# A change to a kernel

A Trainium2 kernel in Tile. Each change is traced through the code before it is run; then its result is given, and at the end why.

## The inputs

From the reference program:

~~~python
D_MODEL = 1024
BATCH = 1
SEQ = 512
DEPTH = 2
N_MIXERS = 2
N_META = 16
EXPAND = 2
E_POOL = EXPAND * D_MODEL
POOL_WINDOWS = (2, 4, 8, 16)
N_POOL_GROUPS = len(POOL_WINDOWS)
POOL_GROUP_DIM = E_POOL // N_POOL_GROUPS
E_HGRN = EXPAND * D_MODEL
HGRN_HEAD_DIM = 128
N_HGRN_HEADS = E_HGRN // HGRN_HEAD_DIM
CHUNK = 64
PAD_FRONT = (-N_META) % CHUNK
N_POOL_LAYERS = (DEPTH + 1) // 2
N_HGRN_LAYERS = DEPTH // 2
EPS = 1e-6
DEPTH_2 = 1
MLA_HEADS = 8
MLA_Q_RANK = 384
MLA_KV_RANK = 256
MLA_NOPE_DIM = 64
MLA_ROPE_DIM = 32
MLA_V_DIM = 64
MLA_QK_DIM = MLA_NOPE_DIM + MLA_ROPE_DIM
FOX_HEADS = 8
FOX_HEAD_DIM = 64
FOX_WIDTH = FOX_HEADS * FOX_HEAD_DIM
MIX_WIDTH = MLA_HEADS * MLA_V_DIM + FOX_WIDTH
ROPE_THETA = 10000.0
BLOCK_Q = 128
IN_SPLITS = (MLA_Q_RANK, MLA_KV_RANK, MLA_ROPE_DIM, FOX_WIDTH, FOX_WIDTH, FOX_WIDTH, FOX_HEADS)
IN_WIDTH = sum(IN_SPLITS)
PEER_HEADS = 8
N_KEYS = 128
N_EXPERTS = N_KEYS * N_KEYS
PEER_QDIM = 256
PEER_HALF = PEER_QDIM // 2
def setup_inputs(seed=0):
    out = dict(first_inputs(seed))
    for name, value in second_inputs(seed + 1).items():
        if name != "x":
            out[name + "_2"] = value
    return out
def setup_inputs(seed=0):
    import zlib
    import numpy as np
    out = dict(_drawn_inputs(seed))
    spreads = {}
    factors = {'b_ada_2': 5.865,
     'norm1_g_2': 8.0,
     'mla_qa_g_2': 8.0,
     'mla_kva_g_2': 8.0,
     'mla_q_g_2': 8.0,
     'mla_k_g_2': 8.0,
     'fox_q_g_2': 8.0,
     'fox_k_g_2': 8.0,
     'norm2_g_2': 6.728}
    for name, (base, spread) in spreads.items():
        noise = np.random.default_rng([zlib.crc32(name.encode()), seed]).standard_normal(out[name].shape)
        drawn = base * np.exp(spread * noise) if base else spread * noise
        out[name] = __import__('jax').numpy.asarray(drawn.astype(out[name].dtype))
    for name, factor in factors.items():
        out[name] = (out[name] * factor).astype(out[name].dtype)
    return out
~~~

## The kernel

This version passes the check below. Parts that the changes do not touch are left out, as marked.

~~~python
from contextlib import ExitStack
import numpy as np
import concourse.bass as bass
import concourse.tile as tile
from concourse import mybir
from concourse._compat import with_exitstack
F32 = mybir.dt.float32
F32R = mybir.dt.float32r
BF = mybir.dt.bfloat16
I32 = mybir.dt.int32
U32 = mybir.dt.uint32
AF = mybir.ActivationFunctionType
ALU = mybir.AluOpType
AX = mybir.AxisListType
PSUM = bass.MemoryType.PSUM
D = 1024
KD = D // 128
T = 512
NM = 16
TT = T + NM
EPS = 1e-6
WINDOWS = (2, 4, 8, 16)
HG = 16
MG = 2
NSLAB = 18
VECS = dict(
    norm_w0=8, norm_w1=8, pool_scale=16, lb0=16, lb1=16, o_norm=16, final_w=8, c=8,
    b_ada=48, g1=8, g2=8, qa_g=3, kva_g=2,
)
VOFF = {}
# ... lines 31 to 34 left out
NVEC = _o
class K:
    pass
def pieces(n):
    return [(0, n - 256), (n - 256, n)]
def w_pools(s, ctx, raw, hl):
    if raw:
        s.wraw = ctx.enter_context(s.tc.tile_pool(name="wraw", reuse_waits="tile", bufs=raw))
    if hl:
        s.whl = ctx.enter_context(s.tc.tile_pool(name="whl", reuse_waits="tile", bufs=hl))
def fetch_w(s, src):
    raw = s.wraw.tile([128, 2048], F32, name="wraw")[:, :src.shape[-1]]
    s.nc.sync.dma_start(out=raw, in_=src)
    return raw
def split_w(s, raw, gran=1024):
    out = []
    for j in range(0, raw.shape[-1], gran):
        a = raw[:, j:j + gran]
        hi, lo = s.gran()
        s.nc.scalar.activation(hi[:, :gran], a, AF.Copy)
        split_lo(s, lo[:, :gran], a, hi[:, :gran])
        out.append((hi, lo))
    return out
def load_w(s, src, gran=1024):
    return split_w(s, fetch_w(s, src), gran)
def split_lo(s, lo, a, hi):
    s.nlo += 1
    eng = s.nc.gpsimd if s.lo_pool[s.nlo % len(s.lo_pool)] else s.nc.vector
    ins = eng.tensor_tensor(lo, a, hi.bitcast(F32), op=ALU.subtract)
    if eng is s.nc.gpsimd:
        s.last_pool = ins
def mm3(s, ps, wh, wl, xh, xl, start, stop):
    nc = s.nc
    nc.tensor.matmul(ps, wh, xh, start=start, stop=False)
    nc.tensor.matmul(ps, wh, xl, start=False, stop=False)
    nc.tensor.matmul(ps, wl, xh, start=False, stop=stop)
def add_sq(s, acc, x, k, pool, tag, bufs):
    nc = s.nc
    if k == 0:
        nc.scalar.activation(acc, x, AF.Square)
        return
    sq = pool.tile([128, x.shape[-1]], F32, name=tag, bufs=bufs)
    nc.scalar.activation(sq, x, AF.Square)
    nc.vector.tensor_tensor(acc, acc, sq, op=ALU.add)
def sum_sq(s, x, n, pool, tags, nk, bufs):
    acc = pool.tile([128, n], F32, name=tags[0])
    for k in range(nk):
        add_sq(s, acc, x[:, k, :], k, pool, tags[1 + k % (len(tags) - 1)], bufs)
    return acc
def token_chunks(n):
    out, t0 = [], 0
    if n % 128:
        out.append((0, n % 128))
        t0 = n % 128
    while t0 < n:
        out.append((t0, t0 + 128))
        t0 += 128
    return out
def bcast_rows(s, dst, r, chunks):
    nc = s.nc
    for g in range(0, len(chunks), 4):
        pb = s.ms.tile([128, 512], F32, name="ms")
        o = 0
        for c in range(g, min(g + 4, len(chunks))):
            a, b = chunks[c]
            nc.tensor.transpose(pb[:, o:o + b - a], r[:b - a, c:c + 1].to_broadcast([b - a, 128]), s.ident[:b - a, :b - a])
            o += b - a
        a0 = chunks[g][0]
        nc.scalar.activation(dst[:, a0:a0 + o], pb[:, :o], AF.Copy)
def rms_cols(s, acc, n, pool, nk=KD):
    nc = s.nc
    chunks = token_chunks(n)
    m = len(chunks)
    ps = s.ms.tile([128, 512], F32, name="ms")
    r = pool.tile([128, 8], F32, name="rms_r", bufs=1)
    nc.gpsimd.memset(r, 1.0)
    for c in reversed(range(m)):
        a, b = chunks[c]
        nc.tensor.matmul(ps[:b - a, c:c + 1], acc[:, a:b], s.ones[:, 0:1], start=True, stop=True)
    for c, (a, b) in enumerate(chunks):
        if c == 0 or c == 1 and chunks[0][1] < 128:
            w = 1 if b - a < 128 else m - c
            nc.vector.tensor_scalar(r[:b - a, c:c + w], ps[:b - a, c:c + w], 1.0 / (nk * 128), EPS, op0=ALU.mult, op1=ALU.add)
    nc.gpsimd.tensor_tensor(r[:, :m], r[:, :m], s.mhalf[:, :m], op=ALU.pow)
    return r, chunks
def rms_rows(s, x, n, dst, pool, nk=KD, tags=("ssq", "ssq_a", "ssq_b"), bufs=1):
    acc = sum_sq(s, x, n, pool, tags, nk, bufs)
    bcast_rows(s, dst, *rms_cols(s, acc, n, pool, nk))
def scaled_split(s, hi, lo, x, vec, nk=KD):
    for k in range(nk):
        split_k(s, hi[:, k, :], lo[:, k, :], x[:, k, :], vec[:, k:k + 1])
def split_k(s, hi, lo, x, col):
    s.nc.scalar.activation(hi, x, AF.Copy, scale=col)
    s.nc.vector.scalar_tensor_tensor(lo, x, col, hi.bitcast(F32), op0=ALU.mult, op1=ALU.subtract)
def mod_begin(s, p):
    nc = s.nc
    s.csil = p.tile([128, D], F32, name="csil")
    c = s.d["c_row"]
    nc.gpsimd.dma_start(out=s.csil, in_=bass.AP(tensor=c.tensor, offset=c.offset, ap=[[0, 128], [1, D]]))
    nc.scalar.activation(s.csil, s.csil, AF.Silu)
    s.mod_pool = p
def mod_part(s, j):
    nc = s.nc
    raw = s.mod_pool.tile([128, D], F32, name="mraw", bufs=2)
    nc.gpsimd.dma_start(out=raw, in_=s.d["w_ada"][j])
    return nc.vector.scalar_tensor_tensor(raw, raw, 1.0, s.csil, op0=ALU.mult, op1=ALU.mult, accum_out=s.mod[:, j:j + 1])
def mod_end(s):
    s.nc.vector.tensor_tensor(s.mod, s.mod, s.vec("b_ada"), op=ALU.add)
def rope_tables(s, p):
    nc = s.nc
    pos = p.tile([128, 4], I32, name="pos")
    nc.gpsimd.dma_start(out=pos, in_=s.d["pos"])
    pf = p.tile([128, 4], F32, name="posf")
    nc.vector.tensor_copy(pf, pos)
    inv = s.cc("invf").rearrange("p (o f) -> p o f", o=1).to_broadcast([128, 4, 16])
    a = p.tile([128, 4, 16], F32, name="ang")
    n = p.tile([128, 4, 16], F32, name="angn")
# ... lines 152 to 165 left out
def hn_tiles(s, ctx):
    ph = ctx.enter_context(s.tc.tile_pool(name="hn", reuse_waits="tile", bufs=1))
    hi = ph.tile([128, KD, TT], F32R, name="hn_hi")
    lo = ph.tile([128, KD, TT], F32R, name="hn_lo")
    return hi, lo, ph.tile([128, TT], F32, name="R")
def pool_layer(s):
    nc, tc, h = s.nc, s.tc, s.h
    with ExitStack() as ctx:
        hctx = ExitStack()
        hi, lo, R = hn_tiles(s, hctx)
        p = ctx.enter_context(tc.tile_pool(name="p1", reuse_waits="tile", bufs=1, side="right"))
        nw = s.vec("norm_w0")
        scaled_split(s, hi, lo, h, nw)
        pre = [load_w(s, s.d["pool_w_v"][0])]
        with tc.tile_pool(name="p1s", reuse_waits="tile", bufs=1, side="right") as ps_:
            rms_rows(s, h, TT, R, ps_)
        PADN = 16
        sa = p.tile([128, 4, PADN + TT], F32, name="sa")
        sb = p.tile([128, 4, PADN + TT], F32, name="sb")
        sc = p.tile([128, 4, PADN + TT], F32, name="sc")
        for z in (sa, sb, sc):
            nc.gpsimd.memset(z[:, :, 0:PADN], 0.0)
        uh = p.tile([128, 4, TT], F32R, name="uh")
        ul = p.tile([128, 4, TT], F32R, name="ul")
        sg = p.tile([128, 4, TT], F32, name="sg")
        state = {}
        mi = iter(range(48))
        def mods(ins, n=1):
            with tc.issue_after(ins.ins):
                for _ in range(n):
                    j = next(mi, None) if hasattr(s, "csil") else None
                    if j is not None:
                        mod_part(s, j)
        def proj(src, evac):
            for j in range(2):
                w = pre.pop() if pre else load_w(s, src[j])
                for mm in range(2):
                    m = 2 * j + mm
                    for a, b in pieces(TT):
                        ps = s.pj.tile([128, 512], F32, name="pj")
# ... lines 206 to 211 left out
        def v_stage(g):
            w = WINDOWS[g]
            def evac(m, a, b, ps):
                ins = nc.vector.tensor_tensor(sa[:, m, PADN + a:PADN + b], ps, R[:, a:b], op=ALU.mult)
                if b == TT:
                    ins = windows(m)
                return ins
            def windows(m):
# ... lines 220 to 227 left out
                u = p.tile([128, TT], F32, name="u", bufs=2)
# ... lines 229 to 232 left out
        def gate_stage(g):
            def evac(m, a, b, ps):
                x = p.tile([128, 272], F32, name="xg", bufs=2)[:, :b - a]
                ins = nc.vector.tensor_tensor(x, ps, R[:, a:b], op=ALU.mult)
                nc.scalar.activation(sg[:, m, a:b], x, AF.Silu)
                return ins
            proj([s.d["pool_w_gate"][2 * g + j] for j in range(2)], evac)
        def grp_stage(g):
            w = load_w(s, s.d["pool_w_grp"][g])
            yh = p.tile([128, 4, TT], F32R, name="yh", bufs=1)
            yl = p.tile([128, 4, TT], F32R, name="yl", bufs=1)
            for m in range(4):
                y = p.tile([128, TT], F32, name="y", bufs=2)
                for a, b in pieces(TT):
                    ps = s.pj.tile([128, 512], F32, name="pj")
# ... lines 248 to 256 left out
        def out_stage(g):
# ... lines 258 to 265 left out
            acc = p.tile([128, 272], F32, name="y", bufs=2)
            A, B = pieces(TT)
            def after(k, piece):
                if piece == 1:
                    x = h[:, k, A[0]:A[1]]
                    split_k(s, nhi[:, k, A[0]:A[1]], nlo[:, k, A[0]:A[1]], x, s.vec("norm_w1")[:, k:k + 1])
                    add_sq(s, acc, x, k, p, "u", 2)
            out_proj(s, srcs, yh, yl, 0, (A, B), by_piece=True, after=after)
            s.hn_r = rms_cols(s, acc, A[1] - A[0], s.const)
        G = len(WINDOWS)
        v_stage(0)
        pm = ctx.enter_context(tc.tile_pool(name="p1m", reuse_waits="tile", bufs=1, side="right"))
# ... lines 278 to 290 left out
def hgrn_layer(s):
    nc, tc, h = s.nc, s.tc, s.h
    with ExitStack() as ctx:
        hctx = s.hctx
        hi, lo, R = s.hn
        p = ctx.enter_context(tc.tile_pool(name="p2", reuse_waits="tile", bufs=1, side="right"))
        w2 = ctx.enter_context(tc.tile_pool(name="p2w", reuse_waits="tile", bufs=2, side="right"))
        A, B = pieces(TT)
# ... lines 299 to 301 left out
        acc = sum_sq(s, xb, B[1] - B[0], w2, ("k", "s1"), KD, 2)
        lb = p.tile([128, 6, 16], F32, name="lb")
# ... lines 304 to 317 left out
        for j in range(1):
            t4 = p.tile([128, 4, T], F32, name=f"pad{j}")
            nc.gpsimd.memset(t4, 0.0)
            pad.append(t4)
        cmask = p.tile([128, TT], F32, name="cmask")
# ... lines 323 to 331 left out
        def proj(w, j, lo_t, after=None):
            res = []
            rng = [(NM, TT)] if lo_t else pieces(TT)
            for a, b in rng:
                ps = s.pj.tile([128, 512], F32, name="pj")
# ... lines 337 to 343 left out
            return res
        def evac(dst, off, pss):
            for a, b, ps in pss:
                nc.vector.tensor_tensor(dst[:, a - off:b - off], ps, R[:, a:b], op=ALU.mult)
        wq = {}
        def load(hd, c):
            wq[hd, c] = load_w(s, s.d["hgrn_w"][hd, c] if hd < HG else s.d["hgrn_w_out"][2 * (HG // 4 - 2) + c])
        def stage_a1(hd):
# ... lines 352 to 356 left out
                def first():
                    bcast_rows(s, R[:, A[0]:A[1]], *rr[0])
                    rr[1] = rms_cols(s, acc, B[1] - B[0], p)
                after = [first, lambda: None, lambda: bcast_rows(s, R[:, B[0]:B[1]], *rr[1])]
            xf = p.tile([128, TT], F32, name="xf")
# ... lines 362 to 364 left out
            xq = p.tile([128, T], F32, name="xq")
            evac(xq, NM, pq)
            x["s1"] = w2.tile([128, TT], F32, name="s1")
            x["k"] = w2.tile([128, TT], F32, name="k")
            nc.scalar.activation(x["s1"], xf, AF.Sigmoid)
            nc.scalar.activation(x["k"], xf, AF.Sigmoid, scale=-1.0)
            x["q"] = w2.tile([128, T], F32, name="q")
            sq = p.tile([128, T], F32, name="sq")
# ... lines 373 to 376 left out
        def stage_a2(hd):
# ... lines 378 to 380 left out
            xi = p.tile([128, TT], F32, name="xi")
            evac(xi, 0, proj(wb, 0, False))
            xg = p.tile([128, T], F32, name="xq")
            evac(xg, NM, proj(wb, 1, True))
            x["V"] = w2.tile([128, 4, 128], F32, name="V")
            pv = s.ms.tile([128, 512], F32, name="ms")
# ... lines 387 to 389 left out
            x["xm"] = w2.tile([128, 16], F32, name="xm")
            nc.vector.tensor_copy(x["xm"], xi[:, 0:16])
            x["sg"] = w2.tile([128, T], F32, name="sg")
            sgm = p.tile([128, T], F32, name="sq")
            nc.scalar.activation(sgm, xg, AF.Sigmoid)
            nc.vector.scalar_tensor_tensor(x["sg"], xg, s.vec("o_norm")[:, hd:hd + 1], sgm, op0=ALU.mult, op1=ALU.mult)
        def blk(ap, B):
            return ap.rearrange("p (n b) -> p n b", b=B)
        def stage_b1(hd):
# ... lines 399 to 403 left out
            b = p.tile([128, TT], F32, name="b")
# ... lines 405 to 408 left out
            for B in (64, 32, 16, 8):
                d = w2.tile([128, T], F32, name="d")
# ... lines 411 to 416 left out
                if B >= 32:
                    Q = p.tile([128, n, B], F32, name=f"Q{B}")
                    Kx = p.tile([128, n, B], F32, name=f"K{B}")
# ... lines 420 to 427 left out
            d = w2.tile([128, T], F32, name="d")
            bv = blk(bt, 8)
            nc.gpsimd.tensor_tensor(blk(d, 8), bv, bv[:, :, 3:4].to_broadcast([128, T // 8, 8]), op=ALU.subtract)
            Qb = p.tile([128, T], F32, name="Qb")
            Kb = p.tile([128, T], F32, name="Kb")
# ... lines 433 to 436 left out
            eb = p.tile([128, T], F32, name="eb")
            nc.scalar.activation(eb, bt, AF.Exp)
            Qe = p.tile([128, T], F32, name="Qe")
            nc.vector.tensor_tensor(Qe, q, eb, op=ALU.mult)
            Ke = p.tile([128, TT], F32, name="Ke")
# ... lines 442 to 444 left out
            KN = NM + 384
            nc.scalar.activation(Ke[:, :KN], Ke[:, :KN], AF.Exp)
            nc.vector.tensor_tensor(Ke[:, :KN], Ke[:, :KN], k[:, :KN], op=ALU.mult)
            pk = s.ms.tile([128, 512], F32, name="ms")
# ... lines 449 to 451 left out
            KT = p.tile([128, 4, 128], F32, name="KT")
            nc.scalar.activation(KT[:, 0:3].rearrange("p a b -> p (a b)"), pk[:, :384], AF.Copy)
            nc.scalar.activation(KT[:NM, 3], pk[:NM, 384:], AF.Copy)
            pm = s.ms.tile([128, 512], F32, name="ms")
            nc.tensor.transpose(pm[:NM, :128], x["xm"], s.ident)
            M = p.tile([16, 128], F32, name="Mt")
            nc.scalar.activation(M, pm[:NM, :128], AF.Copy)
            S = p.tile([128, 4, 128], F32, name="S")
            pS = s.ms.tile([128, 512], F32, name="ms")
# ... lines 461 to 466 left out
            PT = p.tile([128, 4, 128], F32, name="PT")
            p8 = s.ms.tile([128, 512], F32, name="ms")
            pA = s.ms.tile([128, 512], F32, name="ms")
# ... lines 470 to 480 left out
            pB = s.ms.tile([128, 512], F32, name="ms")
# ... lines 482 to 487 left out
        def b2_start(hd):
            x = st[hd]
            V = x["V"]
            Qe, S, PT = x["b"]
            po = s.ms.tile([128, 512], F32, name="ms")
# ... lines 493 to 495 left out
            ss = w2.tile([128, 4], F32, name="ss")
            junk = p.tile([128, 128], F32, name="junk")
# ... lines 498 to 501 left out
            on = p.tile([128, 4, 128], F32, name="on")
            x["on"] = on
            nc.vector.tensor_tensor(on, po.rearrange("p (c e) -> p c e", c=4), ss.rearrange("p (c o) -> p c o", o=1).to_broadcast([128, 4, 128]), op=ALU.mult)
        def b2_end(hd):
            x = st.pop(hd)
            on = x["on"]
            pt = s.ms.tile([128, 512], F32, name="ms")
            for c in range(4):
                nc.tensor.transpose(pt[:, c * 128:(c + 1) * 128], on[:, c], s.ident)
            y = p.tile([128, T], F32, name="sq")
            nc.vector.tensor_tensor(y, pt, x["sg"], op=ALU.mult)
            grp, m = divmod(hd, 4)
            if m == 0:
                yh = p.tile([128, 4, T], F32R, name="yh", bufs=2)
                yl = p.tile([128, 4, T], F32R, name="yl", bufs=2)
# ... lines 517 to 520 left out
        def out(grp, rng=None, js=(0, 1)):
            out_proj(s, [(j, s.d["hgrn_w_out"][2 * grp + j]) for j in js], *ys[grp], NM, [rng or (0, T)], [wq.pop((HG, 0))] if (HG, 0) in wq else [])
        tails = []
        def out_tail(ks, a, b):
            yh, yl = ys[HG // 4 - 1]
            for j in range(2):
                for mm in range(4):
                    m = 4 * j + mm
                    ps = s.pj.tile([128, 512], F32, name="pj")[:, :b - a]
                    for k in ks:
                        wh, wl = tails[j][k // 2]
                        c0 = (k % 2) * 512 + mm * 128
                        mm3(s, ps, wh[:, c0:c0 + 128], wl[:, c0:c0 + 128], yh[:, k, a:b], yl[:, k, a:b], k == ks[0], k == ks[-1])
                    nc.vector.tensor_tensor(h[:, m, NM + a:NM + b], h[:, m, NM + a:NM + b], ps, op=ALU.add)
# ... lines 535 to 537 left out
        L = HG - 1
# ... lines 539 to 555 left out
        s.whl = ctx.enter_context(tc.tile_pool(name="p2t", reuse_waits="tile", bufs=4))
# ... lines 557 to 565 left out
        sq = [w2.tile([128, 2, T // 2], F32, name=n) for n in ("d", "d", "q", "q")]
# ... lines 567 to 570 left out
def out_proj(s, srcs, yh, yl, off, rngs, pre=None, by_piece=False, after=None):
    nc = s.nc
    def piece(w, m, a, b):
        ps = s.pj.tile([128, 512], F32, name="pj")
        for k in range(4):
            wh, wl = w[k // 2]
            c0 = (k % 2) * 512 + m % 4 * 128
            mm3(s, ps[:, :b - a], wh[:, c0:c0 + 128], wl[:, c0:c0 + 128], yh[:, k, a:b], yl[:, k, a:b], k == 0, k == 3)
        nc.vector.tensor_tensor(s.h[:, m, off + a:off + b], s.h[:, m, off + a:off + b], ps[:, :b - a], op=ALU.add)
# ... lines 580 to 592 left out
def bc(ap, shape, at):
    if at == 1:
        return ap.rearrange("p (o n) -> p o n", o=1).to_broadcast(shape)
    return ap.rearrange("p (n o) -> p n o", o=1).to_broadcast(shape)
def attn_layer(s):
# ... lines 598 to 600 left out
    with ExitStack() as ctx:
        w_pools(s, ctx, 2, 3)
        p = ctx.enter_context(tc.tile_pool(name="p4", reuse_waits="tile", bufs=1))
        pa = s.slabs.enter_context(tc.tile_pool(name="p4a", reuse_waits="tile", bufs=1, side="right"))
        def slab(dt):
            return pa.tile([128, 2, T], dt, name="act", bufs=NSLAB)
        act = [slab(F32R) for _ in range(KD)]
        gf = pa.tile([128, 8], F32, name="gf")
        nc.vector.scalar_tensor_tensor(gf, sc1, 1.0, s.vec("g1"), op0=ALU.add, op1=ALU.mult)
        nc.vector.tensor_tensor(gf, gf, s.vec("final_w"), op=ALU.mult)
        def scales(half):
            o = half * 256
            bcast_rows(s, Rs[:, 1], s.fr[:, half, 1], [(o, o + 128), (o + 128, o + 256)])
            bcast_rows(s, Rs[:, 0], s.fr[:, half, 0], [(o, o + 128), (o + 128, o + 256)])
        def hmod(half):
            ts = slice(half * 256, half * 256 + 256)
            for k in range(KD):
                tmp = p.tile([128, T], F32, name="P", bufs=3)[:, :256]
                nc.vector.scalar_tensor_tensor(tmp, x[:, k, ts], gf[:, k:k + 1], Rs[:, 1, ts], op0=ALU.mult, op1=ALU.mult)
                nc.scalar.activation(act[k][:, 0, ts], tmp, AF.Identity, bias=sh1[:, k:k + 1])
                nc.vector.scalar_tensor_tensor(act[k][:, 1, ts], tmp, sh1[:, k:k + 1], act[k][:, 0, ts].bitcast(F32), op0=ALU.add, op1=ALU.subtract)
        scr = p.tile([128, 3, 2, T], F32, name="cqT")
        Rs, sqs = scr[:, 0], [scr[:, 1], scr[:, 2]]
        rows = p.tile([128, 72], F32, name="rows")
        rd = s.d["rows"]
        nc.gpsimd.dma_start(out=rows, in_=bass.AP(tensor=rd.tensor, offset=rd.offset, ap=[[0, 128], [1, 72]]))
        gc = p.tile([128, 4], F32, name="gc")
# ... lines 628 to 633 left out
        rope = p.tile([128, 2, 4, 4, 16], F32, name="rope")
# ... lines 635 to 638 left out
        idb = p.tile([128, 128], BF, name="idb")
        ngb = p.tile([128, 128], BF, name="ngb")
        nc.gpsimd.tensor_copy(idb, s.ident)
        nc.gpsimd.tensor_copy(ngb, s.cc("neg"))
        ckT = p.tile([128, 2, 2, T], F32R, name="ckT")
        Va = p.tile([128, 4, 8, 64], F32, name="Va")
        Vb = p.tile([128, 4, 8, 64], F32, name="Vb")
        kpe = p.tile([128, 4, 32], F32, name="kpe")
        fl = p.tile([128, 4, 8], F32, name="fl")
        fneg = p.tile([128, 4, 8], F32, name="fneg")
        def tm_proj(srcs, n, act, nk, per, tt=range(4)):
            pss = {t: s.pj.tile([128, 512], F32, name="pj") for t in tt}
# ... lines 651 to 665 left out
        def new_raw():
            return p.tile([128, 768], F32, name="raw", bufs=4)
        def inv_rms(ss, n, cols):
            nc.vector.tensor_scalar(ss, ss, 1.0 / n, EPS, op0=ALU.mult, op1=ALU.add)
            nc.gpsimd.tensor_tensor(ss, ss, s.mhalf[:, :cols], op=ALU.pow)
        def head_scale(raw, dh):
            nr = p.tile([128, 8, 96], F32, name="nrm", bufs=2)
            nc.scalar.activation(nr[:, :, :dh], raw, AF.Square)
            ss = p.tile([128, 8], F32, name="hss", bufs=2)
            nc.vector.tensor_reduce(ss, nr[:, :, :dh], axis=AX.X, op=ALU.add)
            inv_rms(ss, dh, 8)
            nc.vector.tensor_tensor(nr[:, :, :dh], raw, bc(ss, [128, 8, dh], 2), op=ALU.mult)
            return nr
        def transposes(src, dh, t, dst, g):
            for half in range(2):
                pt = s.ms.tile([128, 512], F32, name="ms")
                for j in range(4):
                    nc.tensor.transpose(pt[:dh, j * 128:(j + 1) * 128], src[:, 4 * half + j, :dh], s.ident)
                for e in range(2):
                    o = dst[2 * half + e][:dh, :, t * 128:(t + 1) * 128]
                    i = pt[:dh, e * 256:(e + 1) * 256].rearrange("p (j t) -> p j t", j=2)
                    if e:
                        nc.scalar.activation(o, i, AF.Copy, scale=g[:dh])
                    else:
                        nc.vector.tensor_scalar(o, i, g[:dh], None, op0=ALU.mult)
        def fox_raw(ps):
            raw = new_raw()
            nc.scalar.activation(raw[:, :512], ps, AF.Copy)
            return raw[:, :512].rearrange("p (a b) -> p a b", a=8)
        def fox_norm(raw, t, g, dst, last):
            nr = head_scale(raw, 64)
            if last is None:
                nc.gpsimd.memset(nr[:, :, 64:65], 1.0)
            else:
                nc.gpsimd.tensor_copy(nr[:, :, 64:65], last.rearrange("p (h o) -> p h o", o=1))
            transposes(nr, 65, t, dst, g)
        def mla_norm(raw, t, qk, dst, g):
            nr = head_scale(raw, 96)
            a, b = nr[:, :, 64:80], nr[:, :, 80:96]
            tab = [bc(rope[:, qk, j, t], [128, 8, 16], 1) for j in range(4)]
            rt = p.tile([128, 4, 8, 16], F32, name="rt")
            nc.vector.tensor_tensor(rt[:, 0], a, tab[0], op=ALU.mult)
            nc.gpsimd.tensor_tensor(rt[:, 1], b, tab[1], op=ALU.mult)
            nc.vector.tensor_tensor(rt[:, 2], b, tab[2], op=ALU.mult)
            nc.gpsimd.tensor_tensor(rt[:, 3], a, tab[3], op=ALU.mult)
            nc.vector.tensor_tensor(a, rt[:, 0], rt[:, 1], op=ALU.subtract)
            nc.vector.tensor_tensor(b, rt[:, 2], rt[:, 3], op=ALU.add)
            transposes(nr, 96, t, dst, g)
        def c_norm(craw, off, w, nt, gvec, dst):
            ss = p.tile([128, 4], F32, name="css", bufs=2)
            for t in range(4):
                sq = p.tile([128, 8, 96], F32, name="nrm", bufs=2)
# ... lines 718 to 721 left out
            for f in range(nt):
                pt = s.ms.tile([128, 512], F32, name="ms")
# ... lines 724 to 727 left out
        def forget_gates():
            z = fl.rearrange("p a b -> p (a b)")
            za = p.tile([128, 32], F32, name="za")
# ... lines 731 to 733 left out
            lf = p.tile([128, 4, 8], F32, name="lf")
            nc.vector.scalar_tensor_tensor(lf.rearrange("p a b -> p (a b)"), z, 0.0, za, op0=ALU.min, op1=ALU.subtract)
            pf = s.ms.tile([128, 512], F32, name="ms")
# ... lines 737 to 742 left out
        def scores(qT, kT, h, i, dk):
            n = (i + 1) * 128
            sc = s.pj.tile([128, 512], F32, name="pj")
            nc.tensor.matmul(sc[:, :n], qT[h // 2][:dk, h % 2, i * 128:n], kT[h // 2][:dk, h % 2, :n], start=True, stop=False)
            nc.tensor.matmul(sc[:, n - 128:n], idb, ngb, start=False, stop=True)
            return sc
        def attend(sc, V, h, i, f0):
            n = (i + 1) * 128
            if i == 0:
                if h % 2 == 0:
                    cur["ot"] = p.tile([128, 4, 2, 64], F32, name="ot", bufs=1)
                cur["rs"] = p.tile([128, 4], F32, name="rs", bufs=2)
                cur["po"] = s.ms.tile([128, 512], F32, name="ms")
            ot, rs, po = cur["ot"], cur["rs"], cur["po"]
            mx = p.tile([128, 1], F32, name="mx", bufs=4)
            nc.vector.tensor_reduce(mx, sc[:, :n], axis=AX.X, op=ALU.max, negate=True)
            P = p.tile([128, T], F32, name="P", bufs=3)
            nc.scalar.activation(P[:, :n], sc[:, :n], AF.Exp, bias=mx, accum_out=rs[:, i:i + 1])
            pt = s.ms.tile([128, 512], F32, name="ms")
            for b in range(i + 1):
                nc.tensor.transpose(pt[:, b * 128:(b + 1) * 128], P[:, b * 128:(b + 1) * 128], s.ident)
            PT = p.tile([128, T], F32, name="PT", bufs=2)
# ... lines 765 to 774 left out
            if h % 2:
                pt = s.ms.tile([128, 512], F32, name="ms")
# ... lines 777 to 781 left out
                oT[f0 + h // 2] = o
        def stream(units, extra, lead=1):
            q = []
            for n in range(len(units) + lead):
                if n < len(units):
                    qT, kT, V, dk, h, i, f0 = units[n]
                    q.append((scores(qT, kT, h, i, dk), V, h, i, f0))
                if n >= lead:
                    attend(*q[n - lead])
                    q[n - lead] = None
                    if n - lead in extra:
                        extra[n - lead]()
# ... lines 794 to 813 left out
            nc.vector.scalar_tensor_tensor(x[:, k], x[:, k], s.vec("final_w")[:, k:k + 1], Rs[:, 0], op0=ALU.mult, op1=ALU.mult)
# ... lines 815 to 817 left out
        cqT = p.tile([128, 3, 2, T], F32R, name="cqT")
# ... lines 819 to 831 left out
        def mla_q_proj():
            raw = [new_raw().rearrange("p (a b) -> p a b", a=8) for _ in range(4)]
            for half in range(2):
                pss = tm_proj([s.d["w_uq"][half]], 384, lambda k: (cqT[:, k, 0], cqT[:, k, 1]), 3, 1)
                for t in range(4):
                    nc.scalar.activation(raw[t][:, 4 * half:4 * half + 4].rearrange("p a b -> p (a b)"), pss[t][:, :384], AF.Copy)
            return raw
        def mla_k_proj():
            raw = [new_raw().rearrange("p (a b) -> p a b", a=8) for _ in range(4)]
            for half in range(2):
                pss = tm_proj([s.d["w_ukv"][half]], 512, lambda k: (ckT[:, k, 0], ckT[:, k, 1]), 2, 1)
                for t in range(4):
                    pv = pss[t].rearrange("p (h e) -> p h e", h=4)
                    nc.scalar.activation(raw[t][:, 4 * half:4 * half + 4, :64], pv[:, :, :64], AF.Copy)
                    nc.vector.tensor_copy(Va[:, t, 4 * half:4 * half + 4], pv[:, :, 64:])
            for t in range(4):
                nc.gpsimd.tensor_copy(raw[t][:, :, 64:96], bc(kpe[:, t], [128, 8, 32], 1))
            return raw
        extra = {}
        raw_q = mla_q_proj()
        mq = [slab(F32) for _ in range(4)]
        mk = []
        st = {}
        for t in range(4):
            extra[1 + 3 * t] = lambda t=t: mla_norm(raw_q[t], t, 0, mq, gc[:, 0:1])
        def k_start():
            st["raw"] = mla_k_proj()
            mk.extend(slab(F32) for _ in range(4))
        extra[9] = k_start
        for t in range(4):
            extra[14 + 4 * t] = lambda t=t: mla_norm(st["raw"][t], t, 1, mk, gc[:, 1:2])
        stream([(fq, fk, Vb, 65, h, i, 4) for h in range(8) for i in range(4)], extra)
        stream([(mq, mk, Va, 96, h, i, 0) for h in range(8) for i in range(4)], {})
        s.oT = oT
def final_squares(s, a, b, sq):
    s.sq = sq
    for k in range(KD):
        s.nc.scalar.activation(sq[k], s.h[:, k, NM + a:NM + b], AF.Square)
def final_stats(s, half):
    nc = s.nc
    ps = s.ms.tile([128, 512], F32, name="ms")
# ... lines 873 to 883 left out
TD = 384
NA = 80
SIDE = 2
EARLY = 4
H2 = 4
E1, E2 = 1, 2
QU = (1, 3, 5, 7, 9, 11, 13, 15)
GT = 16
CAND = ((0, 2, 16), (2, 2, 5), (4, 4, 3), (8, 8, 1))
def top16(s, p, src, vals, idx, n):
    nc = s.nc
    nc.vector.max(vals[:, 0:8], src)
    nc.vector.max_index(idx[:, 0:8], vals[:, 0:8], src)
    rest = p.tile([128, n], F32, name=f"rest{n}", bufs=2)
    nc.vector.match_replace(rest, vals[:, 0:8], src, -3e38)
    nc.vector.max(vals[:, 8:16], rest)
    nc.vector.max_index(idx[:, 8:16], vals[:, 8:16], rest)
def peer(s, out, stop):
# ... lines 902 to 904 left out
    CG = 3
    with ExitStack() as ctx:
        dram = ctx.enter_context(tc.tile_pool(name="dr", bufs=1, space=bass.MemoryType.DRAM))
        Gd = dram.tile([TD // GT, 128, 128, GT], F32, name="Gd")
        Ad = dram.tile([NA, 128, TD], F32, name="Ad")
        w_pools(s, ctx, 2, 0)
        pt = ctx.enter_context(tc.tile_pool(name="p5t", reuse_waits="tile", bufs=1))
        w_pools(s, ctx, 0, 5)
        p0 = ctx.enter_context(tc.tile_pool(name="p5h", reuse_waits="tile", bufs=1))
        s.lo_pool = (0, 1)
        pA = ctx.enter_context(tc.tile_pool(name="psA", reuse_waits="tile", bufs=2, space=PSUM))
        act = [p0.tile([128, T], F32R, name=f"h2_{k}") for k in range(16)]
        hi, lo = act[0::2], act[1::2]
        actx = ctx.enter_context(ExitStack())
        s.ms = ms = actx.enter_context(tc.tile_pool(name="ps5", reuse_waits="tile", bufs=6, space=PSUM))
        gs = pt.tile([128, 8], F32, name="gs")
        nc.vector.scalar_tensor_tensor(gs, sc2, 1.0, s.vec("g2"), op0=ALU.add, op1=ALU.mult)
        Rs = [pt.tile([128, 256], F32, name=f"R{half}") for half in range(2)]
        def w_o(half, js):
            ts = slice(half * 256, half * 256 + 256)
            for j in js:
                w = load_w(s, s.d["w_o"][j])
                for mm in range(2):
                    m = 2 * j + mm
                    ps = ms.tile([128, 512], F32, name="ms")[:, :256]
                    for n, k in enumerate((4, 5, 6, 7, 0, 1, 2, 3)):
                        wh, wl = w[k // 4]
                        c0 = (k % 4) * 256 + mm * 128
                        mm3(s, ps, wh[:, c0:c0 + 128], wl[:, c0:c0 + 128], s.oT[k][:, 0, ts], s.oT[k][:, 1, ts], n == 0, n == 7)
                    nc.vector.scalar_tensor_tensor(x[:, m, ts], ps, ga1[:, m:m + 1], x[:, m, ts], op0=ALU.mult, op1=ALU.add)
        def squares(half):
            return sum_sq(s, x[:, :, half * 256:half * 256 + 256], 256, pt, ("ssq", "sqb"), KD, 2)
        tail = {}
        def h2(half, ks):
            ts = slice(half * 256, half * 256 + 256)
            for k in ks:
                tmp = pt.tile([128, 256], F32, name="tmp", bufs=2)
# ... lines 942 to 945 left out
                if half:
                    if k % 4 == 0:
                        tail["ps"] = ms.tile([128, 512], F32, name="ms")
# ... lines 949 to 951 left out
        def qp_mm(w, m, ps, a, b):
            for k in range(8):
                wh, wl = w[k // 4]
                c0 = (k % 4) * 256 + (m % 2) * 128
                mm3(s, ps[:, a:b], wh[:, c0:c0 + 128], wl[:, c0:c0 + 128], hi[k][:, a:b], lo[k][:, a:b], k == 0, k == 7)
        w_o(0, range(4))
        acc = squares(0)
# ... lines 959 to 970 left out
        p = ctx.enter_context(tc.tile_pool(name="p5", reuse_waits="tile", bufs=1))
        h2t = p.tile([128, D], F32, name="h2t")
        yg = p.tile([128, D], F32, name="yg")
        nc.gpsimd.memset(yg, 0.0)
        gidx = p.tile([128, 128], I32, name="gidx")
        gg = p.tile([128, 128], F32, name="gg")
        ga = p.tile([128, 128], F32, name="ga")
        w = load_w(s, s.d["w_pq"][0])
        acc = squares(1)
        early = {}
        for m in range(EARLY):
            if m % 2 == 0 and m:
                w = load_w(s, s.d["w_pq"][m // 2])
            ps = ms.tile([128, 512], F32, name="ms")
# ... lines 985 to 991 left out
        def gather_steps():
            for hd in range(8):
                for k in range(16):
                    c = 16 * hd + k
                    row = p.tile([128, D], F32, name="grow", bufs=5)
# ... lines 997 to 1003 left out
                for k in range(16):
                    c = 16 * hd + k
                    row = p.tile([128, D], F32, name="grow", bufs=5)
# ... lines 1007 to 1010 left out
        gsteps = gather_steps()
        def gather(n):
            for _ in range(n):
                next(gsteps, None)
        ublk, vblk = {}, {}
        def u_mm(j):
            if j % 2 == 0:
                w = load_w(s, s.d["peer_ut"][j // 2])
                ublk[j], ublk[j + 1] = w
            wh, wl = ublk.pop(j)
            ps = pA.tile([128, 512], F32, name="A")[:, :TD]
            for k in range(KD):
                c = slice(k * 128, (k + 1) * 128)
                mm3(s, ps, wh[:, c], wl[:, c], hi[k][:, :TD], lo[k][:, :TD], k == 0, k == KD - 1)
            a = p.tile([128, TD], F32, name="gA", bufs=3)
            nc.scalar.activation(a, ps, AF.Gelu_apprx_tanh)
            return a
        with actx:
            q = actx.enter_context(tc.tile_pool(name="p5a", reuse_waits="tile", bufs=1))
            qctx = ExitStack()
            q1 = qctx.enter_context(tc.tile_pool(name="p5q", reuse_waits="tile", bufs=1))
            skT = q1.tile([128, 16, 128], F32, name="skT")
            nc.scalar.dma_start(out=skT, in_=s.d["skT"])
            tv = q.tile([128, 4, 16, 16], F32, name="tv")
            ti = q.tile([128, 4, 16, 16], U32, name="ti")
            tops = q.tile([128, 4, 8, 16], F32, name="tops")
            topc = q.tile([128, 4, 8, 16], U32, name="topc")
            order = (3, 0, 1, 2)
            nu = 0
            for m in range(16):
# ... lines 1041 to 1043 left out
                else:
                    if m % 2 == 0:
                        w = load_w(s, s.d["w_pq"][m // 2])
                    ps = ms.tile([128, 512], F32, name="ms")
                    qp_mm(w, m, ps, 0, 512)
                qp = q1.tile([128, T], F32, name="qp", bufs=2)
                nc.scalar.activation(qp, ps, AF.Copy)
                p2 = ms.tile([128, 512], F32, name="ms")
                for c in range(4):
                    nc.tensor.matmul(p2[:, c * 128:(c + 1) * 128], qp[:, c * 128:(c + 1) * 128], skT[:, m], start=True, stop=True)
                sc = q1.tile([128, 4, 128], F32, name="sc", bufs=2)
# ... lines 1055 to 1057 left out
                if m % 2:
                    hd = m // 2
                    cand = q1.tile([128, 4, 62], F32, name="cand", bufs=2)
# ... lines 1061 to 1072 left out
            q2 = actx.enter_context(tc.tile_pool(name="p5g", reuse_waits="tile", bufs=1))
            iota16 = s.cc("iota")[:, 0:16]
            def post(c):
                ii = ti[:, c].rearrange("p (h two) j -> p h two j", two=2)
                ts_ = tops[:, c]
                g = q.tile([128, 8, 16], F32, name="gate", bufs=2)
                nc.vector.tensor_tensor(g, ts_, ts_[:, :, 0:1].to_broadcast([128, 8, 16]), op=ALU.subtract)
                nc.scalar.activation(g, g, AF.Exp)
                sm = q.tile([128, 8], F32, name="gsum", bufs=2)
# ... lines 1082 to 1085 left out
                pos = q.tile([128, 128], F32, name="pos", bufs=2)
                nc.vector.tensor_copy(pos, topc[:, c].rearrange("p a b -> p (a b)"))
                ja = q.tile([128, 128], F32, name="ja", bufs=1)
                jb = q.tile([128, 128], F32, name="jb", bufs=1)
                cl = q.tile([128, 128], F32, name="cl", bufs=1)
# ... lines 1091 to 1098 left out
                for two in range(2):
                    jf = jb if two else ja
                    xf = q.tile([128, 8, 16], F32, name="xf", bufs=2)
                    nc.vector.tensor_copy(xf, ii[:, :, two])
                    oh = q.tile([128, 8, 16, 16], F32, name="big", bufs=1)
# ... lines 1104 to 1106 left out
                    e = q.tile([128, 128], F32, name=f"e{two}", bufs=2)
# ... lines 1108 to 1113 left out
            def g_steps():
                iota = s.cc("iota")
                for c in range(TD // 128):
                    e = post(c)
                    pt = ms.tile([128, 512], F32, name="ms")
                    for j in range(3):
                        nc.tensor.transpose(pt[:, j * 128:(j + 1) * 128], e[j], s.ident)
                    eT = q2.tile([128, 3, 128], F32, name="eT", bufs=2)
                    nc.scalar.activation(eT.rearrange("p a b -> p (a b)"), pt[:, :384], AF.Copy)
                    yield
                    for t0 in range(0, 128, GT):
                        gb = q2.tile([128, 128, GT], F32, name="gb", bufs=2)
                        for t1 in range(0, GT, 4):
                            pg = ms.tile([128, 512], F32, name="ms")
                            t = t0 + t1
                            L = q2.tile([128, 4, 128], F32, name="L", bufs=3)
                            nc.vector.tensor_tensor(L, bc(iota, [128, 4, 128], 1), bc(eT[:, 0, t:t + 4], [128, 4, 128], 2), op=ALU.is_equal)
                            for t2 in range(4):
                                Rr = q2.tile([128, 128], F32, name="Rr", bufs=6)
                                nc.vector.tensor_scalar(Rr, iota, eT[:, 1, t + t2:t + t2 + 1], eT[:, 2, t + t2:t + t2 + 1], op0=ALU.is_equal, op1=ALU.mult)
                                nc.tensor.matmul(pg[:, t2 * 128:(t2 + 1) * 128], L[:, t2], Rr, start=True, stop=True)
                            nc.scalar.activation(gb[:, :, t1:t1 + 4].rearrange("p e t -> p t e"), pg.rearrange("p (t e) -> p t e", t=4), AF.Copy)
                            yield
                        tb = (c * 128 + t0) // GT
                        nc.scalar.dma_start(out=Gd[tb], in_=gb)
            s.lo_pool = (1,)
            side = g_steps()
            for j in range(nu, NA):
                a = u_mm(j)
                nc.scalar.dma_start(out=Ad[j], in_=a)
                for _ in range(SIDE):
                    next(side, None)
                gather(1 if j >= 24 else 0)
            for _ in side:
                pass
        yp = ctx.enter_context(tc.tile_pool(name="psY", reuse_waits="tile", bufs=1, space=PSUM))
        rctx = ExitStack()
        r = rctx.enter_context(tc.tile_pool(name="p5b", reuse_waits="tile", bufs=1))
        ys = [[yp.tile([128, 512], F32, name=f"y{c}{n}") for n in range(2)] for c in range(TD // 128)]
        s.lo_pool = (0, 0, 0, 1)
        order = []
        n_uv, n_v = (128 - NA) // 2, NA // 2
        iu = iv = 0
        for i in range(64):
            if iv >= n_v or iu < n_uv and iu * n_v <= iv * n_uv:
                order += [NA + 2 * iu, NA + 2 * iu + 1]
                iu += 1
            else:
                order += [2 * iv, 2 * iv + 1]
                iv += 1
        gview = Gd.rearrange("b p e t -> p b e t")
        gcache = {}
        def g_block(j):
            grp = j // 8
            if grp not in gcache:
                t = r.tile([128, TD // GT, 8, GT], F32, name="gr", bufs=3)
                nc.scalar.dma_start(out=t, in_=gview[:, :, grp * 8:(grp + 1) * 8, :])
                gcache[grp] = t
            return gcache[grp][:, :, j % 8, :]
        def v_mm(n, j, a):
            first, last = n == 0, n == len(order) - 1
            w = r.tile([128, TD], F32, name="W", bufs=2)
            nc.vector.tensor_tensor(w.rearrange("p (b t) -> p b t", t=GT), a.rearrange("p (b t) -> p b t", t=GT), g_block(j), op=ALU.mult)
            wh = r.tile([128, TD], F32R, name="Wh", bufs=2)
            wl = r.tile([128, TD], F32R, name="Wl", bufs=2)
# ... lines 1179 to 1191 left out
        left = 256 - (NA - 24)
        done = 0
        for n, j in enumerate(order):
            if j >= NA:
                a = u_mm(j)
            else:
                a = p.tile([128, TD], F32, name="gA", bufs=3)
                nc.scalar.dma_start(out=a, in_=Ad[j])
            v_mm(n, j, a)
            want = left * (n + 1) // (len(order) - 4)
# ... lines 1202 to 1205 left out
        r = ctx.enter_context(tc.tile_pool(name="p5c", reuse_waits="tile", bufs=1))
        yt = r.tile([128, 4, D], F32, name="yt")
# ... lines 1208 to 1210 left out
        for k in range(KD):
            pt = pA.tile([128, 512], F32, name="A")
# ... lines 1213 to 1215 left out
            o = r.tile([128, T], F32, name="o", bufs=2)
# ... lines 1217 to 1219 left out
def body(ctx, tc, d, out, stop=None, dbg=None):
# ... lines 1221 to 1224 left out
    s.gran = lambda: tuple(s.whl.tile([128, 1024], F32R, name=n) for n in ("whi", "wlo"))
    s.lo_pool = (0, 0, 0, 1)
    const = ctx.enter_context(tc.tile_pool(name="const", reuse_waits="tile", bufs=1))
    s.const = const
    pctx = ExitStack()
    s.ms = pctx.enter_context(tc.tile_pool(name="ms", reuse_waits="tile", bufs=4, space=PSUM))
    s.pj = pctx.enter_context(tc.tile_pool(name="pj", reuse_waits="tile", bufs=4, space=PSUM))
    s.h = const.tile([128, KD, TT], F32, name="h")
    vecs = const.tile([128, NVEC], F32, name="vecs")
    nc.sync.dma_start(out=vecs, in_=d["vecs"])
    s.vec = lambda n: vecs[:, VOFF[n]:VOFF[n] + VECS[n]]
    for k in range(KD):
        nc.scalar.dma_start(out=s.h[:, k, :], in_=d["h0"][k])
    cb = const.tile([128, NCONST], F32, name="cb")
    nc.gpsimd.dma_start(out=cb, in_=d["consts"])
    s.cb = cb
    s.ident = cb[:, COFF["ident"]:COFF["ident"] + 128]
    s.corr = cb[:, COFF["corr"]:COFF["corr"] + 64]
    s.ones = cb[:, COFF["ones"]:COFF["ones"] + 128]
    s.mhalf = cb[:, COFF["mhalf"]:COFF["mhalf"] + 32]
    s.cc = lambda n: cb[:, COFF[n]:COFF[n] + CONSTS[n].shape[1]]
    s.mod = const.tile([128, 48], F32, name="mod")
    s.fr = const.tile([128, 2, 3, 2], F32, name="fr")
    s.of = const.tile([128, KD, 2], F32, name="of")
    nc.gpsimd.tensor_copy(s.of[:, :, 0], s.ones[:, 0:KD])
    fw = s.vec("final_w")
    nc.gpsimd.tensor_tensor(s.of[:, :, 1], fw, fw, op=ALU.mult)
    s.sin = const.tile([128, 4, 16], F32, name="sin")
    s.cos = const.tile([128, 4, 16], F32, name="cos")
    def dump(name, t):
        if dbg is not None and name in dbg:
            nc.sync.dma_start(out=dbg[name], in_=t)
    s.dump = dump
    wctx = ExitStack()
# ... lines 1259 to 1288 left out
    def lev(B):
        return (sp // (2 * B) == tp // (2 * B)) & (sp // B % 2 == 0) & (tp // B % 2 == 1)
# ... lines 1291 to 1299 left out
CONSTS = _consts()
COFF = {}
# ... lines 1302 to 1305 left out
NCONST = _o
# ... lines 1307 to 1310 left out
    h0 = np.concatenate([f["meta_tokens"], f["x"][0]], axis=0).T
# ... lines 1312 to 1316 left out
        final_w=f["final_norm_w"], c=f["c_2"][0], b_ada=f["b_ada_2"], g1=f["norm1_g_2"], g2=f["norm2_g_2"],
# ... lines 1318 to 1347 left out
_SHARED = {"peer_vt": "peer_v"}
def kernel(**inputs):
# ... lines 1350 to 1353 left out
    for name, a in layout(inputs).items():
# ... lines 1355 to 1357 left out
        d[name] = nc.dram_tensor(f"in_{name}_dram", a.shape, mybir.dt.from_np(a.dtype), kind="ExternalInput").ap()
    d["peer_vt"] = d["peer_v"].rearrange("(p j two) c -> p j (two c)", p=128, two=2)
    out = nc.dram_tensor("out_0_dram", (KD, 128, T), F32, kind="ExternalOutput").ap()
# ... lines 1361 to 1366 left out
~~~

## The check

Each version is built for the chip and then run in the instruction-level simulator with its race detector on. The run must end, and the outputs must be finite and agree with the reference within bounds. A version can fail by a data race, a semaphore race, a deadlock, NaN or inf, wrong values, a read of memory that it has not written, or a refusal by the build. The simulator fills memory that was never written with NaN and refuses most reads of bytes that still belong to an earlier tile. Tile gives a tile its slot at its first write; tiles of one tag take their slots in the order in which the code first writes them, while other ready work may be reordered; a deadlock over slots is found when the kernel is built. The race detector takes semaphore waits and drains, with what follows from them, as order. Queue order serves between TensorE's matmuls and transposes, except in the row-tile case below; on another engine it does not order a compute instruction's write after an earlier compute instruction's read, whatever the distance. It also counts as data races, when nothing orders them, two engines on one PSUM bank and 32-partition quadrant, reads included; two matmuls from different row tiles of one tiling mode into one bank and quadrant; and two Pool instructions in which different Q7 cores both read or both write the same 16 partitions, the cores being counted from each operand's start partition. A wait on an engine's compute instruction covers its earlier compute instructions. Most reads of SBUF or PSUM bytes last written under another tensor's name are refused, padding included.

## Change 1, to the kernel above

~~~diff
--- before.py
+++ after.py
@@ -21,6 +21,8 @@
 EPS = 1e-6
 WINDOWS = (2, 4, 8, 16)
 HG = 16
+KS = 2
+SQP = 1
 MG = 2
 NSLAB = 18
 VECS = dict(
@@ -68,14 +70,14 @@
     nc.tensor.matmul(ps, wh, xh, start=start, stop=False)
     nc.tensor.matmul(ps, wh, xl, start=False, stop=False)
     nc.tensor.matmul(ps, wl, xh, start=False, stop=stop)
-def add_sq(s, acc, x, k, pool, tag, bufs):
+def add_sq(s, acc, x, k, pool, tag, bufs, eng=None):
     nc = s.nc
     if k == 0:
         nc.scalar.activation(acc, x, AF.Square)
         return
     sq = pool.tile([128, x.shape[-1]], F32, name=tag, bufs=bufs)
     nc.scalar.activation(sq, x, AF.Square)
-    nc.vector.tensor_tensor(acc, acc, sq, op=ALU.add)
+    (eng or nc.vector).tensor_tensor(acc, acc, sq, op=ALU.add)
 def sum_sq(s, x, n, pool, tags, nk, bufs):
     acc = pool.tile([128, n], F32, name=tags[0])
     for k in range(nk):
@@ -117,9 +119,6 @@
             nc.vector.tensor_scalar(r[:b - a, c:c + w], ps[:b - a, c:c + w], 1.0 / (nk * 128), EPS, op0=ALU.mult, op1=ALU.add)
     nc.gpsimd.tensor_tensor(r[:, :m], r[:, :m], s.mhalf[:, :m], op=ALU.pow)
     return r, chunks
-def rms_rows(s, x, n, dst, pool, nk=KD, tags=("ssq", "ssq_a", "ssq_b"), bufs=1):
-    acc = sum_sq(s, x, n, pool, tags, nk, bufs)
-    bcast_rows(s, dst, *rms_cols(s, acc, n, pool, nk))
 def scaled_split(s, hi, lo, x, vec, nk=KD):
     for k in range(nk):
         split_k(s, hi[:, k, :], lo[:, k, :], x[:, k, :], vec[:, k:k + 1])
@@ -175,10 +174,20 @@
         hi, lo, R = hn_tiles(s, hctx)
         p = ctx.enter_context(tc.tile_pool(name="p1", reuse_waits="tile", bufs=1, side="right"))
         nw = s.vec("norm_w0")
-        scaled_split(s, hi, lo, h, nw)
-        pre = [load_w(s, s.d["pool_w_v"][0])]
+        h0 = s.d["h0"].rearrange("k p t -> p k t")
+        nc.sync.dma_start(out=h[:, 0:2], in_=h0[:, 0:2])
+        pre = [fetch_w(s, s.d["pool_w_v"][0])]
+        for k in range(2, KD, 2):
+            nc.sync.dma_start(out=h[:, k:k + 2], in_=h0[:, k:k + 2])
+        nc.gpsimd.dma_start(out=s.cb, in_=s.d["consts"])
+        scaled_split(s, hi[:, 0:KS], lo[:, 0:KS], h[:, 0:KS], nw, KS)
+        pre = [split_w(s, pre[0])]
+        scaled_split(s, hi[:, KS:], lo[:, KS:], h[:, KS:], nw[:, KS:], KD - KS)
         with tc.tile_pool(name="p1s", reuse_waits="tile", bufs=1, side="right") as ps_:
-            rms_rows(s, h, TT, R, ps_)
+            acc = ps_.tile([128, TT], F32, name="ssq")
+            for k in range(KD):
+                add_sq(s, acc, h[:, k], k, ps_, "ssq_a", 2, nc.gpsimd if SQP else nc.vector)
+            bcast_rows(s, R, *rms_cols(s, acc, TT, ps_))
         PADN = 16
         sa = p.tile([128, 4, PADN + TT], F32, name="sa")
         sb = p.tile([128, 4, PADN + TT], F32, name="sb")
@@ -883,6 +892,9 @@
     nc.vector.tensor_tensor(r[:, 1], r[:, 0], r[:, 1], op=ALU.mult)
 TD = 384
 NA = 80
+G0, GR = 24, 4
+PRE = 6
+RP = ()
 SIDE = 2
 EARLY = 4
 H2 = 4
@@ -1013,6 +1025,12 @@
             for _ in range(n):
                 next(gsteps, None)
         ublk, vblk = {}, {}
+        early_g = [0]
+        def ahead(j, gather):
+            nc.scalar.dma_start(out=Ad[j], in_=u_mm(j))
+            n = max(0, j + 1 - G0) * GR // 4
+            gather(n - early_g[0])
+            early_g[0] = max(n, early_g[0])
         def u_mm(j):
             if j % 2 == 0:
                 w = load_w(s, s.d["peer_ut"][j // 2])
@@ -1130,7 +1148,8 @@
                             nc.vector.tensor_tensor(L, bc(iota, [128, 4, 128], 1), bc(eT[:, 0, t:t + 4], [128, 4, 128], 2), op=ALU.is_equal)
                             for t2 in range(4):
                                 Rr = q2.tile([128, 128], F32, name="Rr", bufs=6)
-                                nc.vector.tensor_scalar(Rr, iota, eT[:, 1, t + t2:t + t2 + 1], eT[:, 2, t + t2:t + t2 + 1], op0=ALU.is_equal, op1=ALU.mult)
+                                eng = nc.gpsimd if t2 in RP else nc.vector
+                                eng.tensor_scalar(Rr, iota, eT[:, 1, t + t2:t + t2 + 1], eT[:, 2, t + t2:t + t2 + 1], op0=ALU.is_equal, op1=ALU.mult)
                                 nc.tensor.matmul(pg[:, t2 * 128:(t2 + 1) * 128], L[:, t2], Rr, start=True, stop=True)
                             nc.scalar.activation(gb[:, :, t1:t1 + 4].rearrange("p e t -> p t e"), pg.rearrange("p (t e) -> p t e", t=4), AF.Copy)
                             yield
@@ -1138,19 +1157,18 @@
                         nc.scalar.dma_start(out=Gd[tb], in_=gb)
             s.lo_pool = (1,)
             side = g_steps()
-            for j in range(nu, NA):
-                a = u_mm(j)
-                nc.scalar.dma_start(out=Ad[j], in_=a)
-                for _ in range(SIDE):
-                    next(side, None)
-                gather(1 if j >= 24 else 0)
+            while True:
+                ahead(nu, gather)
+                if not sum(next(side, 0) is None for _ in range(SIDE)):
+                    break
+                nu += 1
+            nu += 1
             for _ in side:
                 pass
         yp = ctx.enter_context(tc.tile_pool(name="psY", reuse_waits="tile", bufs=1, space=PSUM))
         rctx = ExitStack()
         r = rctx.enter_context(tc.tile_pool(name="p5b", reuse_waits="tile", bufs=1))
         ys = [[yp.tile([128, 512], F32, name=f"y{c}{n}") for n in range(2)] for c in range(TD // 128)]
-        s.lo_pool = (0, 0, 0, 1)
         order = []
         n_uv, n_v = (128 - NA) // 2, NA // 2
         iu = iv = 0
@@ -1189,7 +1207,13 @@
                     nc.tensor.matmul(ys[c][n2], wh[:, cs], vh[:, ns], start=first, stop=False)
                     nc.tensor.matmul(ys[c][n2], wh[:, cs], vl[:, ns], start=False, stop=False)
                     nc.tensor.matmul(ys[c][n2], wl[:, cs], vh[:, ns], start=False, stop=last)
-        left = 256 - (NA - 24)
+        for j in range(nu, NA):
+            ahead(j, gather)
+            if j == NA - PRE:
+                g_block(order[0])
+                g_block(next(j for j in order if j < NA))
+        s.lo_pool = (0, 0, 0, 1)
+        left = 256 - early_g[0]
         done = 0
         for n, j in enumerate(order):
             if j >= NA:
@@ -1233,10 +1257,7 @@
     vecs = const.tile([128, NVEC], F32, name="vecs")
     nc.sync.dma_start(out=vecs, in_=d["vecs"])
     s.vec = lambda n: vecs[:, VOFF[n]:VOFF[n] + VECS[n]]
-    for k in range(KD):
-        nc.scalar.dma_start(out=s.h[:, k, :], in_=d["h0"][k])
     cb = const.tile([128, NCONST], F32, name="cb")
-    nc.gpsimd.dma_start(out=cb, in_=d["consts"])
     s.cb = cb
     s.ident = cb[:, COFF["ident"]:COFF["ident"] + 128]
     s.corr = cb[:, COFF["corr"]:COFF["corr"] + 64]
~~~

### Trace

1. The hunks in order:
- Constants `KS = 2`, `SQP = 1` are added.
- `add_sq` gains `eng`, which picks the engine of the `acc` add.
- `rms_rows` is removed.
- `pool_layer`: the loads of `h` now come as four sync DMAs, the load of `s.cb` is a gpsimd DMA, the split of the norm input is in two parts, raw weights are fetched before being split, and the squares are summed on Pool with tag `ssq_a`, bufs 2.
- Constants `G0, GR, PRE, RP` are added, along with `early_g` and `ahead`.
- `Rr` may go to Pool for `t2 in RP`.
- The `u_mm` loop becomes `while True`, with the remainder moved after the `v_mm` definition, two `g_block` prefetches, and `left` taken from `early_g`.
- `body`: the `h0` DMAs and the `consts` DMA into `cb` are removed.

2. `add_sq` with `eng`. Question: is a Pool add legal here? `acc` is an SBUF tile of `ps_`, `sq` is an SBUF tile, all F32, none in PSUM, so Pool may take them. k = 0 writes `acc` by ScalarE `Square`. k = 1..7 write `sq` on ScalarE and add on Pool, in place on the same partitions 0..127, so each Q7 core stays on its own 16. Tile makes the ScalarE-to-Pool waits. Other callers pass no `eng` and fall to `nc.vector`. Legal as written.

3. Removal of `rms_rows`. Its printed caller was `rms_rows(s, h, TT, R, ps_)`, which is replaced. `hgrn_layer` and `peer` use `sum_sq`. Whether an omitted line calls it is not shown.

4. `h` loads. `h0` is `[8, 128, 528]` by its former per-`k` use; `rearrange("k p t -> p k t")` gives `[128, 8, 528]`. Slices `0:2`, `2:4`, `4:6`, `6:8` cover all eight rows of `h`, each with the partition on dim 0 and 528 contiguous floats last. `scaled_split` on `h[:, 0:KS]` reads rows 0 and 1 with `nw` columns 0 and 1; the second call passes `nw[:, 2:]` and 6 rows, so columns 2..7. All eight `hi`/`lo` rows are written. No shape slips.

5. `pre` holds one raw tile from `fetch_w`, then `pre = [split_w(s, pre[0])]`. `proj` pops a list of (hi, lo) pairs, as `load_w` used to return. One raw slot is used in the meantime, as earlier.

6. `bcast_rows(s, R, *rms_cols(s, acc, TT, ps_))` reads `s.ones`, `s.mhalf` and `s.ident`, all views of `cb`. Inside `pool_layer` the DMA `nc.gpsimd.dma_start(out=s.cb, in_=s.d["consts"])` is issued before these, so RAW tracking orders them. Within this function the order holds.

7. The same bytes elsewhere. Question: does anything read `cb` before `pool_layer` issues that DMA? In `body` the old order was: `cb = const.tile(...)`, DMA into `cb`, views, then
`nc.gpsimd.tensor_copy(s.of[:, :, 0], s.ones[:, 0:KD])`.
The diff removes the DMA and leaves this copy. `s.ones` is `cb[:, COFF["ones"]:COFF["ones"] + 128]`, so the copy reads columns `COFF["ones"]` to `+8` of `cb` on 128 partitions.

8. Could `pool_layer` run earlier than that copy? It uses `s.h`, `s.vec` and `s.cb`. `s.h` is assigned in `body` after the pools, `s.cb` just after the `cb` tile, and the printed lines from there through `s.of`, `s.sin`, `s.cos`, `dump` and `wctx` are contiguous, with no call to it. The omitted part of `body` after this starts behind `wctx = ExitStack()`. The four omitted lines at its head come before `s.h` exists. So in trace order the copy comes first and the only visible write to `cb` comes later.

9. What the machine does with that. Dependencies are recorded by access history in trace order: at the copy, `cb` has no writer, hence no RAW edge; the later DMA instead becomes a WAR successor that must wait for the copy. So no schedule can place the load before the read. `cb` is also a tile whose slot comes at its first write, and that write follows the read. The bytes of `cb` at the copy are never written under that name; the simulator has them as NaN. The neighbouring `tensor_tensor(s.of[:, :, 1], fw, fw, ...)` reads `vecs`, still loaded in `body`, and is sound.

10. Consequence: `s.of[:, :, 0]` would hold unwritten data rather than ones. Its readers are in left-out lines. The read itself is the first event, ahead of any output.

11. `while True` loop. `g_steps` yields 3 × (1 + 8 × 4) = 99 times. Each trip takes two: 49 full trips, the 50th gets one None and one 0, the 51st gets 0 and breaks. Then `nu += 1` steps past the last `ahead(nu)`. The starting `nu` is set partly in omitted lines. `u_mm` pairs by `j % 2` with `ublk`, and `j` stays consecutive, so parity is kept.

12. `ahead`: at j = 23, n = 0; at j = 24, n = 1; at j = 50, n = 27; at j = 79, n = 56. The old code gave one gather per j ≥ 24, also 56 by j = 79. `left = 256 - 56 = 200`, equal to the old `256 - (80 - 24)`. Agrees.

13. Prefetch at j = 74: `order[0]` is 80 (0 ≤ 0 takes the first branch), group 10; the first j < 80 is 0, group 0. The `gr` tag has 3 slots; first writes go group 10, then group 0, which matches the use order in `v_mm`. `Gd` writes were all issued before, since `side` ran out. The generator's `j` does not leak into the loop. If the starting `nu` put the remainder past 74, the prefetch would merely be skipped and `g_block` would load later.

14. `RP = ()`, so `Rr` stays on VectorE. `lo_pool` stays `(1,)` through the remainder and is reset before the final loop.

15. Weighing: the arithmetic, shapes and the second half trace through. The `tensor_copy` from `s.ones` stands before the sole printed write of `cb` on every schedule, because the later DMA is ordered behind it. The forecast is a refused read of never-written memory, found at that copy; the less likely forms are a refusal during the build or NaN reported later.

Verdict before the run: it reads memory that it has not written, or goes out of bounds (chance of passing: 4 in 100).

### Result

The version read memory that it had not written, or went out of bounds.

~~~text
RuntimeError: Attempt to read data for sbuf tensor cb_67 (id: 8) accessed memory that's uninitialized
~~~

## Trying a fix

Steps 7 to 9 found it: the uninitialized sbuf tensor `cb_67` is `cb`, read by the `s.of` copy from `s.ones`. The copy must follow the deferred load. Moving it into `pool_layer` keeps the load behind those of `h`; restoring the load in `body` would not.

~~~diff
--- before.py
+++ after.py
@@ -189,4 +189,5 @@
                 add_sq(s, acc, h[:, k], k, ps_, "ssq_a", 2, nc.gpsimd if SQP else nc.vector)
             bcast_rows(s, R, *rms_cols(s, acc, TT, ps_))
+        nc.gpsimd.tensor_copy(s.of[:, :, 0], s.ones[:, 0:KD])
         PADN = 16
         sa = p.tile([128, 4, PADN + TT], F32, name="sa")
@@ -1268,5 +1269,4 @@
     s.fr = const.tile([128, 2, 3, 2], F32, name="fr")
     s.of = const.tile([128, KD, 2], F32, name="of")
-    nc.gpsimd.tensor_copy(s.of[:, :, 0], s.ones[:, 0:KD])
     fw = s.vec("final_w")
     nc.gpsimd.tensor_tensor(s.of[:, :, 1], fw, fw, op=ALU.mult)
~~~

The copy now stands after the `cb` load in program order, so Tile makes it wait for that DMA. No tile or slot is added, and `s.of` keeps its first write in `body`. The remaining risk is a left-out line of `body` that reads `cb` or `s.of` too early, or a fault in the moved `u_mm` loop, whose starting `nu` is partly hidden. The traced counts make success more likely than not. Chance of passing: 83 in 100.

The patched version passed the check.

The run confirms the cure: the copy now follows the load of `cb`, and the patched version, not run on a chip, passes. It does not test the other hunks one by one. The copy now sits behind the load and outside the setup in `body`; the deferred load and the rest of the change stay. Placing it right after the `cb` DMA would serve too. The forecast rightly marked the left-out lines of `body` as a risk.

## Why change 1 failed

The rule comes from the check: a version fails by a read of memory that it has not written. Before the change, the DMA into `cb` stood in `body` ahead of every printed read through its views, and Tile made the copy wait for it.

A chip would be harmed by the failing version wherever the left-out lines read that column: by the code order the copy takes leftover SBUF bytes into `s.of[:, :, 0]`, and nothing printed rewrites it.

The trace in hindsight. Step 7 decided it by finding the copy that stayed behind; steps 8 and 9 closed the way out by trace order and the write-after-read edge, and they hold. Steps 11 to 13 recount alike: 3 × 33 = 99 yields, break on trip 51, `left` = 200, prefetch at j = 74 of groups 10 and 0.

Step 3 on other callers of `rms_rows`, step 10 on the readers of `s.of`, and step 11 on the starting `nu` rested on left-out lines. The patched version keeps the moved loads and the Pool sum of squares, so the simulator accepts those.

To carry over. When a change moves the load of a tile to a later function, list each read through every view of that tile, such as `s.ones` of `cb`, and check that none stays before the new place in code order, unless an earlier write fills the bytes that it reads.
